# A change to a kernel

A Trainium2 kernel in Tile for eight cores. Each change is traced through the code before it is run; then its result is given, and at the end why.

## The inputs

From the reference program:

~~~python
D_MODEL = 2048
BATCH = 1
SEQ = 512
DEPTH = 1
N_MIXERS = 2
GRID_W = 64
N_HEADS = 16
HEAD_DIM = D_MODEL // N_HEADS
WIN_H_MAX = 8
WIN_W = 16
CONV_WIDTH = 31
D_FF = 4 * D_MODEL
N_CONV_LAYERS = (DEPTH + N_MIXERS - 1) // N_MIXERS
N_NA_LAYERS = DEPTH // N_MIXERS
NORM_EPS = 1e-5
kernel_name = "hybrid_conformer_natten_encoder"
_drawn_inputs = setup_float32
def setup_float32(seed: int = 0) -> dict:
    key = jax.random.key(0)
    ks = jax.random.split(key, 24)
    def nrm(k, shape, scale):
        return jax.random.normal(k, shape, jnp.float32) * scale
    d = D_MODEL
    return {
        "x": nrm(ks[0], (BATCH, SEQ, d), 1.0),
        "norm_mix_g": 1.0 + nrm(ks[1], (DEPTH, d), 0.02),
        "norm_ffn_g": 1.0 + nrm(ks[2], (DEPTH, d), 0.02),
        "final_norm_g": 1.0 + nrm(ks[3], (d,), 0.02),
        "conv_w_pw1": nrm(ks[4], (N_CONV_LAYERS, d, 2 * d), d ** -0.5),
        "conv_b_pw1": nrm(ks[5], (N_CONV_LAYERS, 2 * d), 0.02),
        "conv_w_dw": nrm(ks[6], (N_CONV_LAYERS, CONV_WIDTH, d), CONV_WIDTH ** -0.5),
        "conv_b_dw": nrm(ks[7], (N_CONV_LAYERS, d), 0.02),
        "conv_ln_g": 1.0 + nrm(ks[8], (N_CONV_LAYERS, d), 0.02),
        "conv_ln_b": nrm(ks[9], (N_CONV_LAYERS, d), 0.02),
        "conv_w_pw2": nrm(ks[10], (N_CONV_LAYERS, d, d), d ** -0.5),
        "conv_b_pw2": nrm(ks[11], (N_CONV_LAYERS, d), 0.02),
        "na_w_qkv": nrm(ks[12], (N_NA_LAYERS, d, 3 * d), d ** -0.5),
        "na_b_qkv": nrm(ks[13], (N_NA_LAYERS, 3 * d), 0.02),
        "na_rpb": nrm(ks[14], (N_NA_LAYERS, N_HEADS, 2 * WIN_H_MAX - 1, 2 * WIN_W - 1), 0.1),
        "na_w_o": nrm(ks[15], (N_NA_LAYERS, d, d), d ** -0.5),
        "na_b_o": nrm(ks[16], (N_NA_LAYERS, d), 0.02),
        "ffn_w_up": nrm(ks[17], (DEPTH, d, D_FF), d ** -0.5),
        "ffn_w_down": nrm(ks[18], (DEPTH, D_FF, d), D_FF ** -0.5),
    }
def setup_float32(seed=0):
    import zlib
    import numpy as np
    out = dict(_drawn_inputs(seed))
    spreads = {}
    factors = {'norm_mix_g': 4.394,
     'norm_ffn_g': 3.32,
     'final_norm_g': 8.683,
     'conv_b_pw1': 4.394,
     'conv_ln_g': 4.199,
     'conv_ln_b': 4.88,
     'conv_b_pw2': 3.203,
     'conv_b_dw': 7.13}
    for name, (base, spread) in spreads.items():
        noise = np.random.default_rng([zlib.crc32(name.encode()), seed]).standard_normal(out[name].shape)
        drawn = base * np.exp(spread * noise) if base else spread * noise
        out[name] = __import__('jax').numpy.asarray(drawn.astype(out[name].dtype))
    for name, factor in factors.items():
        out[name] = (out[name] * factor).astype(out[name].dtype)
    return out
def setup_inputs():
    return {k: jnp.asarray(v).astype(jnp.bfloat16) for k, v in setup_float32(0).items()}
~~~

## The kernel

This version passes the check below.

~~~python
from contextlib import ExitStack
import concourse.bass as bass
from concourse import masks, mybir
BF = mybir.dt.bfloat16
F32 = mybir.dt.float32
I32 = mybir.dt.int32
ALU = mybir.AluOpType
ACT = mybir.ActivationFunctionType
ENG = mybir.EngineType
AX = mybir.AxisListType
R8 = ("core_a", "core_b", "hbm")
G8 = [list(range(8))]
T, D, FF = 512, 2048, 8192
EPS = 1e-5
MAGIC = float(0x5F3759DF)
LO, NT = (0, 240), (240, 272)
SBLK = ((0, 112), (0, 128, 144))
def input_shard_spec():
    return {
        "x": (None, None, R8),
        "norm_mix_g": (None, R8),
        "conv_w_dw": (None, None, R8),
        "conv_b_dw": (None, R8),
        "conv_ln_g": (None, R8),
        "conv_ln_b": (None, R8),
        "conv_w_pw2": (None, None, R8),
        "conv_b_pw2": (None, R8),
        "norm_ffn_g": (None, R8),
        "final_norm_g": (R8,),
        "ffn_w_up": (None, None, R8),
        "ffn_w_down": (None, None, R8),
    }
def kernel(tc, ins, outs):
    nc = tc.nc
    V, S, P, TE, SP = nc.vector, nc.scalar, nc.gpsimd, nc.tensor, nc.sync
    out = outs[0][0]
    x = ins["x"][0]
    sync_dep = mybir.DependencyInfo(mybir.DependencyClass.Sync, mybir.DependencyReason.DATA)
    def gate(dma, inst):
        tc.add_manual_dep(dma.ins, inst.ins.name, sync_dep, reason="paces a weights load")
    def rsqrt(pool, v, n, tag, scale=1.0, bias=0.0):
        hx = pool.tile([128, n], F32, name=f"hx_{tag}")
        y = pool.tile([128, n], F32, name=f"y_{tag}")
        t = pool.tile([128, n], F32, name=f"t_{tag}")
        if scale == 1.0 and bias == 0.0:
            z = v
        else:
            zt = pool.tile([128, n], F32, name=f"z_{tag}")
            z = zt[:]
            V.tensor_scalar(out=z, in0=v, scalar1=scale, scalar2=bias, op0=ALU.mult, op1=ALU.add)
        V.tensor_scalar(out=y[:].bitcast(I32), in0=z.bitcast(I32), scalar1=-0.5, scalar2=MAGIC, op0=ALU.mult, op1=ALU.add)
        V.tensor_scalar(out=hx[:], in0=v, scalar1=0.5 * scale, scalar2=0.5 * bias, op0=ALU.mult, op1=ALU.add)
        for _ in range(2):
            if n == 1:
                V.tensor_scalar(out=t[:], in0=y[:], scalar1=y[:, 0:1], scalar2=hx[:, 0:1], op0=ALU.mult, op1=ALU.mult)
            else:
                V.tensor_tensor(out=t[:], in0=y[:], in1=y[:], op=ALU.mult)
                V.tensor_tensor(out=t[:], in0=t[:], in1=hx[:], op=ALU.mult)
            V.scalar_tensor_tensor(out=y[:], in0=t[:], scalar=1.5, in1=y[:], op0=ALU.subtract, op1=ALU.mult)
        return y
    es = ExitStack()
    with es:
        per = es.enter_context(tc.sbuf_pool(name="per", bufs=1))
        wk = es.enter_context(tc.sbuf_pool(name="wk", bufs=2))
        psm = es.enter_context(tc.psum_pool(name="psm", bufs=4))
        pst = es.enter_context(tc.psum_pool(name="pst", bufs=2))
        psc = es.enter_context(tc.psum_pool(name="psc", bufs=2))
        up = [per.tile([128, 16, 256], BF, name=f"up{j}") for j in range(4)]
        dn = [per.tile([128, 8, 2, 256], BF, name=f"dn{j}") for j in range(4)]
        h_all = [[per.tile([128, 8, NT[h]], BF, name=f"ha{h}{c}") for c in range(2)] for h in range(2)]
        ss_all = per.tile([128, 8, 4], F32, name="ssa")
        hnat = per.tile([128, 4, 256], BF, name="hnat")
        r2sq = per.tile([128, 4], F32, name="r2sq")
        gfin = per.tile([128, 256], BF, name="gfin")
        ident = per.tile([128, 128], BF, name="ident")
        s_all = [None, [per.tile([128, 8, NT[1]], BF, name=f"sa1{c}") for c in range(2)]]
        st_all = [per.tile([128, 8, 2, 2 * len(SBLK[h])], F32, name=f"sta{h}") for h in range(2)]
        pw2 = per.tile([128, 16, 256], BF, name="pw2")
        xTr = per.tile([128, 2, 512], BF, name="xTr")
        xTbg = per.tile([128, 2, 512], BF, name="xTbg")
        hb = per.tile([128, 2, 512], BF, name="hb")
        identf = per.tile([128, 128], F32, name="identf")
        ones1 = per.tile([128, 1], BF, name="ones1")
        prm = per.tile([128, 12], F32, name="prm")
        bg5 = per.tile([128, 2], F32, name="bg5")
        bpg = per.tile([128, 2], F32, name="bpg")
        y = [per.tile([128, 2, NT[h]], BF, name=f"y{h}") for h in range(2)]
        sq = [per.tile([128, 2, NT[h]], BF, name=f"sq{h}") for h in range(2)]
        early = tc.sbuf_pool(name="early", bufs=1)
        ep = early.__enter__()
        s_all[0] = [ep.tile([128, 8, NT[0]], BF, name=f"sa0{c}") for c in range(2)]
        xs = [ep.tile([128, 2, 256], BF, name=f"xs{h}") for h in range(2)]
        xT = [[ep.tile([128, 8, 256], BF, name=f"xT{h}{c}") for c in range(2)] for h in range(2)]
        xg = [[ep.tile([128, 256], BF, name=f"xg{h}{c}") for c in range(2)] for h in range(2)]
        ssx_all = ep.tile([128, 8, 4], F32, name="ssxa")
        rB = ep.tile([128, 512], F32, name="rB")
        w1 = [ep.tile([128, 8, 2, 256], BF, name=f"w1_{c}") for c in range(2)]
        MD = [ep.tile([128, 34, 64], BF, name=f"MD{c}") for c in range(4)]
        U = ep.tile([128, 2, 2, 272], BF, name="U")
        onesr = ep.tile([1, 256], BF, name="onesr")
        wz = ep.tile([128, 512], BF, name="wz")
        grow = ep.tile([2, 128], BF, name="grow")
        prows = ep.tile([12, 128], BF, name="prows")
        wrow = ep.tile([62, 2, 64], BF, name="wrow")
        bd_row = ep.tile([1, 4, 64], BF, name="bd_row")
        bd2 = ep.tile([1, 4, 2, 64], BF, name="bd2")
        gm = ep.tile([128, 2], F32, name="gm")
        man = tc.manual_schedule(engines={ENG.PE, ENG.DVE, ENG.Activation, ENG.SP, ENG.Pool})
        man.__enter__()
        S.dma_start(out=grow[:], in_=ins["norm_mix_g"][0].rearrange("(c f) -> c f", f=128))
        for h in range(2):
            SP.dma_start(out=xs[h][:], in_=x[256 * h:256 * h + 256, :].rearrange("(b p) d -> p b d", p=128))
        pid = SP.partition_id()
        c0 = pid * 256
        masks.make_identity(nc, ident[:])
        wdv = ins["conv_w_dw"][0].rearrange("t (c j f) -> (t c) j f", c=2, j=2)
        def load_param(e, i):
            nm = ("conv_ln_g", "conv_ln_b", "conv_b_pw2", "norm_ffn_g")[i]
            e.dma_start(out=prows[4 + 2 * i:6 + 2 * i, :], in_=ins[nm][0].rearrange("(c f) -> c f", f=128))
        V.memset(wz[:], 0.0)
        warm = wk.tile([128, 1], F32, name="warm")
        V.memset(warm[:], 0.0)
        S.activation(warm[:], warm[:], ACT.Silu)
        load_param(S, 3)
        load_param(S, 2)
        S.dma_start(out=bd_row[:], in_=ins["conv_b_dw"].rearrange("o (c f) -> o c f", f=64))
        V.memset(U[:], 0.0)
        Tt = ep.tile([128, 2, 2, 34], BF, name="Tt")
        V.memset(Tt[:], 0.0)
        V.memset(ones1[:], 1.0)
        V.memset(onesr[:], 1.0)
        i64 = ep.tile([128, 64], BF, name="i64")
        V.tensor_tensor(out=i64[:], in0=ident[:, 0:64], in1=ident[:, 64:128], op=ALU.add)
        V.tensor_copy(identf[:], ident[:])
        w1v = ins["conv_w_pw1"][0].rearrange("(r c p) (g n) -> p c r g n", c=2, p=128, g=2)
        def load_w1(c, rr, g, after=None):
            d = SP.dma_start(out=w1[c][:, 4 * rr:4 * rr + 4, g, :], in_=w1v[:, c, 4 * rr:4 * rr + 4, g, bass.ds(c0, 256)])
            if after is not None:
                gate(d, after)
        load_w1(0, 0, 1)
        b1 = ins["conv_b_pw1"][0].rearrange("(g n) -> g n", g=2)
        for g in range(2):
            SP.dma_start(out=prows[2 * g:2 * g + 2, :], in_=b1[g, bass.ds(c0, 256)].rearrange("(c f) -> c f", f=128))
        pw2v = ins["conv_w_pw2"][0].rearrange("(k p) n -> p k n", p=128)
        upv = ins["ffn_w_up"][0].rearrange("(k p) n -> p k n", p=128)
        dnv = ins["ffn_w_down"][0].rearrange("(r m p) n -> p r m n", p=128, m=8)
        pieces = []
        for q in range(4):
            ks = slice(4 * q, 4 * q + 4)
            pieces.append((pw2[:, ks, :], pw2v[:, ks, :]))
        for j in range(4):
            for q in range(4):
                ks = slice(4 * q, 4 * q + 4)
                pieces.append((up[j][:, ks, :], upv[:, ks, 256 * j:256 * j + 256]))
        for j in range(4):
            for m in range(2):
                for q in range(2):
                    rs = slice(4 * q, 4 * q + 4)
                    pieces.append((dn[j][:, rs, m, :], dnv[:, rs, 2 * j + m, :]))
        pieces.append((gfin[:], ins["final_norm_g"][:].unsqueeze(0).to_broadcast([128, 256])))
        def feed(after, n=1):
            for _ in range(min(n, len(pieces))):
                o, i = pieces.pop(0)
                gate(SP.dma_start(out=o, in_=i), after)
        pace = {"on": False, "cols": 0}
        def tick(inst, n):
            if pace["on"]:
                pace["cols"] += n
                if pace["cols"] >= 1700:
                    pace["cols"] = 0
                    feed(inst)
        b_a, b_g, ln_g, ln_b, b_p2, g_f = (prm[:, 2 * a:2 * a + 2] for a in range(6))
        def warm_pe(n):
            for _ in range(n):
                wp = psc.tile([128, 512], F32, name="bc")
                TE.matmul(wp[:], wz[:, 0:128], wz[:], start=True, stop=True)
        def mix_gain():
            pp = pst.tile([128, 2], BF, name="tr")
            TE.transpose(pp[:], grow[:], ident[0:2, 0:2])
            V.tensor_copy(gm[:], pp[:])
        def params():
            pp = pst.tile([128, 12], BF, name="tr")
            TE.transpose(pp[:], prows[:], ident[0:12, 0:12])
            V.tensor_copy(prm[:], pp[:])
            V.tensor_scalar(out=bg5[:], in0=b_g, scalar1=0.5, scalar2=None, op0=ALU.mult)
            V.tensor_tensor(out=bpg[:], in0=b_p2, in1=g_f, op=ALU.mult)
        def taps():
            pw = psc.tile([64, 2, 62], F32, name="bc")
            for j in range(2):
                TE.matmul(pw[:, j, :], wrow[:, j, :], ident[0:62, 0:62], start=True, stop=True)
            for q in range(2):
                V.tensor_scalar(
                    out=Tt[64 * q:64 * q + 64, :, :, 2 - q:33 - q].rearrange("p c j t -> p j t c"),
                    in0=pw[:].rearrange("p j (t c) -> p j t c", c=2),
                    scalar1=0.5, scalar2=None, op0=ALU.mult)
        def tap_matrix(cj, e):
            e.tensor_tensor(
                out=MD[cj][:], in0=i64[:].unsqueeze(1).to_broadcast([128, 34, 64]),
                in1=Tt[:, cj // 2, cj % 2, :].unsqueeze(2).to_broadcast([128, 34, 64]), op=ALU.mult)
        def x_half(h):
            tp = pst.tile([128, 2, 256], BF, name="tr")
            for c in range(2):
                for b in range(2):
                    TE.transpose(tp[:, c, 128 * b:128 * b + 128], xs[h][:, b, 128 * c:128 * c + 128], ident[:])
            return tp
        def x_half_out(h, tp):
            for c in range(2):
                l = V.tensor_scalar(out=xg[h][c][:], in0=tp[:, c, :], scalar1=gm[:, c:c + 1], scalar2=None, op0=ALU.mult)
                first = l if c == 0 else first
            S.copy(xTr[:, :, 256 * h:256 * h + 256], tp[:])
            return first
        def send(cc, sem, dst, src):
            inc = cc.remote_dma_broadcast_einops(dst, src, remote_sem=sem, repeat="R p f -> S p R f")
            cc.wait_inc(sem, inc, acquire=[dst])
        def x_stats(h):
            for b in range(2):
                scr = wk.tile([128, 256], BF, name="scr2", bufs=1)
                S.activation(scr[:], xs[h][:, b, :], ACT.Square, accum_out=ssx[:, 2 * h + b:2 * h + b + 1])
        def x_scale():
            v = wk.tile([128, 4], F32, name="xv")
            V.tensor_reduce(out=v[:], in_=ssx_all[:].rearrange("p r s -> p s r"), axis=AX.X, op=ALU.add)
            return rsqrt(wk, v[:], 4, "x", 1.0 / D, EPS)
        def x_scale_rows(r):
            bt = psc.tile([128, 512], F32, name="bc")
            for b in range(4):
                TE.transpose(bt[:, 128 * b:128 * b + 128], r[:, b:b + 1].to_broadcast([128, 128]), identf[:])
            S.copy(rB[:], bt[:])
        def proj_mm(a, h, g, co, c, first, last, rr=None):
            ps = a[2 * co + 1 - g]
            for r in (range(8) if rr is None else range(4 * rr, 4 * rr + 4)):
                l = TE.matmul(ps[:], w1[c][:, r, g, co * 128:co * 128 + 128], xT[h][c][:, r, :],
                              start=(first and r == 0), stop=(last and r == 7))
                tick(l, 256)
        def glu_gate(a, h, co):
            gp = a[2 * co]
            rb = rB[:, 256 * h:256 * h + 256]
            tg = wk.tile([128, 256], F32, name="tg")
            V.tensor_tensor(out=tg[:], in0=gp[:], in1=rb, op=ALU.mult)
            S.activation(tg[:], tg[:], ACT.Tanh, bias=bg5[:, co:co + 1], scale=0.5)
            th = wk.tile([128, 256], F32, name="th")
            S.activation(th[:], tg[:], ACT.Copy, bias=1.0)
            return th
        def glu_out(a, h, co, th):
            ap = a[2 * co + 1]
            rb = rB[:, 256 * h:256 * h + 256]
            ar = wk.tile([128, 256], F32, name="ar")
            V.tensor_tensor(out=ar[:], in0=ap[:], in1=rb, op=ALU.mult)
            i0 = 8 + h * 128
            for j in range(2):
                for q in range(2):
                    V.scalar_tensor_tensor(
                        out=U[64 * q:64 * q + 64, co, j, i0:i0 + 128], in0=ar[64 * j:64 * j + 64, q:256:2],
                        scalar=b_a[64 * j:64 * j + 64, co:co + 1],
                        in1=th[64 * j:64 * j + 64, q:256:2], op0=ALU.add, op1=ALU.mult)
        def conv_mm(h, c):
            n = NT[h] // 2
            cv = psm.tile([128, 2, n], F32, name="mm")
            for j in range(2):
                cj = 2 * c + j
                TE.matmul(cv[:, j, :], bd2[:, cj, :, :], onesr[:, 0:n], start=True, stop=False)
                for d in range(17):
                    o = LO[h] // 2 + d
                    last = TE.matmul(cv[:, j, :], MD[cj][:, 2 * d:2 * d + 2, :], U[:, c, j, o:o + n], start=False, stop=(d == 16))
                    tick(last, n)
            return cv
        def conv_out(h, c, cv):
            for j in range(2):
                js = slice(64 * j, 64 * j + 64)
                for p in range(2):
                    o = y[h][js, c, 1 - p:NT[h]:2]
                    i = cv[64 * p:64 * p + 64, j, :]
                    if j == 0:
                        V.tensor_copy(o, i)
                    else:
                        S.copy(o, i)
                V.tensor_tensor(out=sq[h][js, c, :], in0=y[h][js, c, :], in1=y[h][js, c, :], op=ALU.mult)
        def stats(h, cc, sem):
            nb = len(SBLK[h])
            sp_ = pst.tile([128, 2, 2 * nb], F32, name="tr")
            for c in range(2):
                for i, src in enumerate((y[h], sq[h])):
                    for b, t0 in enumerate(SBLK[h]):
                        TE.matmul(sp_[:, c, nb * i + b:nb * i + b + 1], src[:, c, t0:t0 + 128], ones1[:], start=True, stop=True)
            ss = wk.tile([128, 2, 2 * nb], F32, name=f"stl{h}")
            V.tensor_scalar(out=ss[:], in0=sp_[:], scalar1=1.0 / D, scalar2=None, op0=ALU.mult)
            inc = cc.remote_dma_broadcast_einops(st_all[h][:], ss[:], remote_sem=sem, repeat="R p c f -> S p R c f")
            cc.wait_inc(sem, inc, acquire=[st_all[h][:]])
        def ln_stats(h):
            nb = len(SBLK[h])
            e = wk.tile([128, 2 * nb], F32, name=f"lnE{h}")
            first = V.tensor_reduce(out=e[:], in_=st_all[h][:].rearrange("p r c s -> p s (r c)"), axis=AX.X, op=ALU.add)
            v = wk.tile([128, nb], F32, name=f"lnV{h}")
            V.tensor_tensor(out=v[:], in0=e[:, 0:nb], in1=e[:, 0:nb], op=ALU.mult)
            V.tensor_tensor(out=v[:], in0=e[:, nb:2 * nb], in1=v[:], op=ALU.subtract)
            V.tensor_scalar(out=v[:], in0=v[:], scalar1=0.0, scalar2=EPS, op0=ALU.max, op1=ALU.add)
            r = rsqrt(wk, v[:], nb, f"ln{h}")
            mr = wk.tile([128, nb], F32, name=f"lnM{h}")
            V.tensor_tensor(out=mr[:], in0=e[:, 0:nb], in1=r[:], op=ALU.mult)
            return r, mr
        def ln_apply(h, r, mr, cc, sems):
            bc = []
            for src in (r, mr):
                bt = psc.tile([128, 272], F32, name="bc")
                for b, t0 in enumerate(SBLK[h]):
                    TE.transpose(bt[:, t0:t0 + 128], src[:, b:b + 1].to_broadcast([128, 128]), identf[:])
                bc.append(bt)
            for c in range(2):
                t1 = wk.tile([128, NT[h]], F32, name="t1")
                V.tensor_tensor(out=t1[:], in0=y[h][:, c, :], in1=bc[0][:, 0:NT[h]], op=ALU.mult)
                V.tensor_tensor(out=t1[:], in0=t1[:], in1=bc[1][:, 0:NT[h]], op=ALU.subtract)
                sl = wk.tile([128, NT[h]], BF, name="sl")
                S.activation(sl[:], t1[:], ACT.Silu, bias=ln_b[:, c:c + 1], scale=ln_g[:, c:c + 1])
                send(cc, sems[c], s_all[h][c][:], sl[:])
        def pw2_mm(h):
            ps = [psm.tile([128, NT[h]], F32, name="mm") for _ in range(2)]
            for c in range(2):
                for m in range(2):
                    for r in range(8):
                        l = TE.matmul(ps[m][:], pw2[:, 2 * r + c, 128 * m:128 * m + 128], s_all[h][c][:, r, :],
                                      start=(c == 0 and r == 0), stop=(c == 1 and r == 7))
                        tick(l, NT[h])
            return ps
        def pw2_out(h, ps, cc, sems):
            lo, hi = LO[h], LO[h] + NT[h]
            for m in range(2):
                hg = wk.tile([128, NT[h]], BF, name="hg")
                V.scalar_tensor_tensor(out=hg[:], in0=ps[m][:], scalar=g_f[:, m:m + 1], in1=xTbg[:, m, lo:hi],
                                       op0=ALU.mult, op1=ALU.add)
                send(cc, sems[m], h_all[h][m][:], hg[:])
            for m in range(2):
                V.scalar_tensor_tensor(out=hb[:, m, lo:hi], in0=ps[m][:], scalar=b_p2[:, m:m + 1], in1=xTr[:, m, lo:hi],
                                       op0=ALU.add, op1=ALU.add)
        def h_natural(b, ssl):
            tp = pst.tile([128, 256], BF, name="tr")
            for m in range(2):
                TE.transpose(tp[:, 128 * m:128 * m + 128], hb[:, m, 128 * b:128 * b + 128], ident[:])
            V.tensor_copy(hnat[:, b, :], tp[:])
            scr = wk.tile([128, 256], BF, name="scr2", bufs=1)
            S.activation(scr[:], tp[:], ACT.Square, accum_out=ssl[:, b:b + 1])
        def x_residual():
            for m in range(2):
                S.activation(xTbg[:, m, :], xTr[:, m, :], ACT.Identity, bias=bpg[:, m:m + 1], scale=g_f[:, m:m + 1])
        def up_mm(h, m, c, ps):
            for r in range(8):
                l = TE.matmul(ps[:], up[m // 2][:, 2 * r + c, 128 * (m % 2):128 * (m % 2) + 128], h_all[h][c][:, r, :],
                              start=(c == 0 and r == 0), stop=(c == 1 and r == 7))
            return l
        def up_out(h, ps):
            rl = wk.tile([128, NT[h]], BF, name="rl")
            S.activation(rl[:], ps[:], ACT.Relu)
            fs = wk.tile([128, NT[h]], BF, name="fs", bufs=4)
            V.tensor_tensor(out=fs[:], in0=rl[:], in1=rl[:], op=ALU.mult)
            return fs
        def up_tile(h):
            return psm.tile([128, NT[h]], F32, name="mm")
        ssx = wk.tile([128, 4], F32, name="ssx")
        with tc.collective(replica_groups=G8, sems=11, stream="a",
                           shared_outs=[t[:] for hh in xT for t in hh] + [t[:] for t in s_all[0] + h_all[0]]
                           + [t[:] for t in st_all] + [ssx_all[:]]) as cc:
            sm = cc.sems
            P.dma_start(out=wrow[:], in_=wdv)
            for i in range(2):
                load_param(P, i)
            warm_pe(5)
            mix_gain()
            x_stats(0)
            l = x_half_out(0, x_half(0))
            for rr, g in ((0, 0), (1, 1), (1, 0)):
                load_w1(0, rr, g, l)
            for rr in range(2):
                for g in (1, 0):
                    load_w1(1, rr, g)
            send(cc, sm[0], xT[0][0][:], xg[0][0][:])
            x_stats(1)
            send(cc, sm[2], ssx_all[:], ssx[:])
            send(cc, sm[1], xT[0][1][:], xg[0][1][:])
            tp1 = x_half(1)
            warm_pe(3)
            taps()
            warm_pe(6)
            tap_matrix(2, P)
            tap_matrix(0, V)
            V.tensor_copy(bd2[:], bd_row[:].unsqueeze(2).to_broadcast([1, 4, 2, 64]))
            x_half_out(1, tp1)
            send(cc, sm[3], xT[1][0][:], xg[1][0][:])
            send(cc, sm[4], xT[1][1][:], xg[1][1][:])
            tap_matrix(3, P)
            a = [psm.tile([128, 256], F32, name="mm") for _ in range(4)]
            for rr in range(2):
                for g in (1, 0):
                    for co in range(2):
                        proj_mm(a, 0, g, co, 0, True, False, rr)
            r = x_scale()
            tap_matrix(1, V)
            x_scale_rows(r)
            params()
            pace["on"] = True
            for co in range(2):
                for rr in range(2):
                    for g in (1, 0):
                        proj_mm(a, 0, g, co, 1, False, True, rr)
            glu_out(a, 0, 0, glu_gate(a, 0, 0))
            x_residual()
            cv0 = conv_mm(0, 0)
            glu_out(a, 0, 1, glu_gate(a, 0, 1))
            conv_out(0, 0, cv0)
            cv1 = conv_mm(0, 1)
            conv_out(0, 1, cv1)
            a = [psm.tile([128, 256], F32, name="mm") for _ in range(4)]
            proj_mm(a, 1, 1, 0, 0, True, False)
            stats(0, cc, sm[5])
            proj_mm(a, 1, 1, 0, 1, False, True)
            th = glu_gate(a, 1, 0)
            for c in range(2):
                proj_mm(a, 1, 0, 0, c, c == 0, c == 1)
            r, mr = ln_stats(0)
            glu_out(a, 1, 0, th)
            for c in range(2):
                proj_mm(a, 1, 1, 1, c, c == 0, c == 1)
            ln_apply(0, r, mr, cc, sm[6:8])
            th = glu_gate(a, 1, 1)
            pace["on"] = False
            for c in range(2):
                proj_mm(a, 1, 0, 1, c, c == 0, c == 1)
            glu_out(a, 1, 1, th)
            cv0 = conv_mm(1, 0)
            conv_out(1, 0, cv0)
            pace["on"] = True
            ps = pw2_mm(0)
            pace["on"] = False
            pw2_out(0, ps, cc, sm[8:10])
            cv1 = conv_mm(1, 1)
            conv_out(1, 1, cv1)
            ups = [up_tile(0), up_tile(0)]
            up_mm(0, 0, 0, ups[0])
            stats(1, cc, sm[10])
        early.__exit__(None, None, None)
        fpool = es.enter_context(tc.sbuf_pool(name="fpool", bufs=1))
        f = [fpool.tile([128, 8, 512], BF, name=f"f{m}") for m in range(8)]
        fin = [up[b][:].rearrange("p k n -> p (k n)")[:, 0:2064].bitcast(F32).rearrange("p (r f) -> p r f", r=8) for b in range(4)]
        with tc.collective(replica_groups=G8, sems=21, stream="b",
                           shared_outs=[t[:] for t in f] + [ss_all[:]]
                           + [t[:] for t in s_all[1] + h_all[1]]) as cc:
            sm = cc.sems
            def send_f(h, m, fs):
                send(cc, sm[h * 8 + m], f[m][:, :, LO[h]:LO[h] + NT[h]], fs[:])
            up_mm(0, 1, 0, ups[1])
            for m in range(8):
                if m < 2:
                    u = ups[m]
                else:
                    u = up_tile(0)
                    up_mm(0, m, 0, u)
                if m == 3:
                    ln_apply(1, r, mr, cc, sm[17:19])
                l = up_mm(0, m, 1, u)
                send_f(0, m, up_out(0, u))
                if m in (0, 1, 6, 7):
                    feed(l, 1)
                if m == 0:
                    r, mr = ln_stats(1)
                if m == 5:
                    ps = pw2_mm(1)
                    pw2_out(1, ps, cc, sm[19:21])
            ssl = wk.tile([128, 4], F32, name="ssl")
            ups = [up_tile(1), up_tile(1)]
            for m in range(2):
                up_mm(1, m, 0, ups[m])
            for m in range(8):
                if m < 2:
                    u = ups[m]
                else:
                    u = up_tile(1)
                    up_mm(1, m, 0, u)
                l = up_mm(1, m, 1, u)
                send_f(1, m, up_out(1, u))
                feed(l, 1 if m < 6 else len(pieces))
                if m < 4:
                    h_natural(m, ssl)
                if m == 3:
                    send(cc, sm[16], ss_all[:], ssl[:])
            V.tensor_reduce(out=r2sq[:], in_=ss_all[:].rearrange("p r s -> p s r"), axis=AX.X, op=ALU.add)
            V.tensor_scalar(out=r2sq[:], in0=r2sq[:], scalar1=1.0 / D, scalar2=EPS, op0=ALU.mult, op1=ALU.add)
            V.reciprocal(r2sq[:], r2sq[:])
        epst = wk.tile([128, 1], F32, name="epst")
        V.memset(epst[:], EPS)
        root = wk.tile([128, 1], F32, name="root")
        S.activation(root[:], epst[:], ACT.Sqrt)
        fin3 = [up[3][:].rearrange("p k n -> p (k n)")[:, 2048 * i:2048 * i + 1024].bitcast(F32).rearrange("p (r f) -> p r f", r=8)
                for i in range(2)]
        sf3 = per.tile([128, 8, 2], F32, name="sf3")
        with tc.collective(replica_groups=G8, sems=6, stream="a", shared_outs=fin[0:3] + fin3 + [sf3[:]]) as cc:
            sm = cc.sems
            def inv_rms(ss):
                sf = wk.tile([128, 1], F32, name="sf")
                V.tensor_reduce(out=sf[:], in_=ss, axis=AX.X, op=ALU.add)
                rt = wk.tile([128, 1], F32, name="rt")
                S.activation(rt[:], sf[:], ACT.Sqrt, bias=epst[:, 0:1], scale=1.0 / D)
                rf = wk.tile([128, 1], F32, name="rf")
                V.reciprocal(rf[:], rt[:])
                return rf
            def down(ps, b, lo, hi):
                for m in range(8):
                    for r in range(8):
                        TE.matmul(ps[:], f[m][:, r, 128 * b:128 * b + 128], dn[m // 2][:, r, m % 2, lo:hi],
                                  start=(m == 0 and r == 0), stop=(m == 7 and r == 7))
            for b in range(3):
                ps = psm.tile([128, 256], F32, name="mm")
                down(ps, b, 0, 256)
                h2 = wk.tile([128, 256], F32, name="h2")
                V.scalar_tensor_tensor(out=h2[:], in0=ps[:], scalar=r2sq[:, b:b + 1], in1=hnat[:, b, :],
                                       op0=ALU.mult, op1=ALU.add)
                msg = wk.tile([128, 129], F32, name="msg")
                scr = wk.tile([128, 256], BF, name="scr2", bufs=1)
                S.activation(scr[:], h2[:], ACT.Square, accum_out=msg[:, 128:129])
                V.tensor_tensor(out=msg[:, 0:128].bitcast(BF), in0=h2[:], in1=gfin[:], op=ALU.mult)
                send(cc, sm[b], fin[b], msg[:])
                rf = inv_rms(fin[b][:, :, 128:129].rearrange("p r s -> p s r"))
                ot = wk.tile([128, 8, 256], BF, name="scr")
                ov = out[128 * b:128 * b + 128, :].rearrange("p (r f) -> p r f", r=8)
                V.tensor_scalar(out=ot[:], in0=fin[b][:, :, 0:128].bitcast(BF), scalar1=rf[:, 0:1], scalar2=None, op0=ALU.mult)
                SP.dma_start(out=ov, in_=ot[:])
            b = 3
            sq3 = wk.tile([128, 2], F32, name="sq3")
            for hf in range(2):
                lo, hi = 128 * hf, 128 * hf + 128
                ps = psm.tile([128, 128], F32, name="mm")
                down(ps, b, lo, hi)
                h2 = wk.tile([128, 128], F32, name="h2")
                V.scalar_tensor_tensor(out=h2[:], in0=ps[:], scalar=r2sq[:, b:b + 1], in1=hnat[:, b, lo:hi],
                                       op0=ALU.mult, op1=ALU.add)
                scr = wk.tile([128, 256], BF, name="scr2", bufs=1)
                S.activation(scr[:, 0:128], h2[:], ACT.Square, accum_out=sq3[:, hf:hf + 1])
                msg = wk.tile([128, 64], F32, name="msg3")
                V.tensor_tensor(out=msg[:].bitcast(BF), in0=h2[:], in1=gfin[:, lo:hi], op=ALU.mult)
                if hf == 1:
                    send(cc, sm[5], sf3[:], sq3[:])
                send(cc, sm[3 + hf], fin3[hf], msg[:])
            rf = inv_rms(sf3[:].rearrange("p r s -> p (r s)"))
            ot = wk.tile([128, 8, 256], BF, name="scr")
            ov = out[128 * b:128 * b + 128, :].rearrange("p (r f) -> p r f", r=8)
            V.tensor_scalar(out=ot[:, :, 0:128], in0=fin3[0].bitcast(BF), scalar1=rf[:, 0:1], scalar2=None, op0=ALU.mult)
            V.tensor_scalar(out=ot[:, 0:4, 128:256], in0=fin3[1][:, 0:4, :].bitcast(BF), scalar1=rf[:, 0:1], scalar2=None, op0=ALU.mult)
            S.activation(ot[:, 4:8, 128:256], fin3[1][:, 4:8, :].bitcast(BF), ACT.Copy, scale=rf[:, 0:1])
            SP.dma_start(out=ov[:, 0:4, :], in_=ot[:, 0:4, :])
            S.dma_start(out=ov[:, 4:8, :], in_=ot[:, 4:8, :])
        man.__exit__(None, None, None)
~~~

## The check

Each version is built for the chip and then run in the instruction-level simulator with its race detector on. The run must end, and the outputs must be finite and agree with the reference within bounds. A version can fail by a data race, a semaphore race, a deadlock, NaN or inf, wrong values, a read of memory that it has not written, or a refusal by the build. The simulator fills memory that was never written with NaN and refuses most reads of bytes that still belong to an earlier tile. Tile gives a tile its slot at its first write; tiles of one tag take their slots in the order in which the code first writes them, while other ready work may be reordered; a deadlock over slots is found when the kernel is built.

## Change 1, to the kernel above

~~~diff
--- before.py
+++ after.py
@@ -95,15 +95,15 @@
         ssx_all = ep.tile([128, 8, 4], F32, name="ssxa")
         rB = ep.tile([128, 512], F32, name="rB")
         w1 = [ep.tile([128, 8, 2, 256], BF, name=f"w1_{c}") for c in range(2)]
-        MD = [ep.tile([128, 34, 64], BF, name=f"MD{c}") for c in range(4)]
-        U = ep.tile([128, 2, 2, 272], BF, name="U")
+        MD = [ep.tile([128, 2, 36, 32], BF, name=f"MD{c}") for c in range(4)]
+        U = ep.tile([128, 2, 4, 136], BF, name="U")
         onesr = ep.tile([1, 256], BF, name="onesr")
-        wz = ep.tile([128, 512], BF, name="wz")
+        wz = hb[:].rearrange("p m t -> p (m t)")[:, 0:512]
         grow = ep.tile([2, 128], BF, name="grow")
         prows = ep.tile([12, 128], BF, name="prows")
-        wrow = ep.tile([62, 2, 64], BF, name="wrow")
-        bd_row = ep.tile([1, 4, 64], BF, name="bd_row")
-        bd2 = ep.tile([1, 4, 2, 64], BF, name="bd2")
+        wrow = ep.tile([62, 4, 32], BF, name="wrow")
+        bd_row = ep.tile([1, 8, 32], BF, name="bd_row")
+        bd2 = ep.tile([1, 8, 4, 32], BF, name="bd2")
         gm = ep.tile([128, 2], F32, name="gm")
         man = tc.manual_schedule(engines={ENG.PE, ENG.DVE, ENG.Activation, ENG.SP, ENG.Pool})
         man.__enter__()
@@ -113,24 +113,25 @@
         pid = SP.partition_id()
         c0 = pid * 256
         masks.make_identity(nc, ident[:])
-        wdv = ins["conv_w_dw"][0].rearrange("t (c j f) -> (t c) j f", c=2, j=2)
+        wdv = ins["conv_w_dw"][0].rearrange("t (c j f) -> (t c) j f", c=2, j=4)
         def load_param(e, i):
             nm = ("conv_ln_g", "conv_ln_b", "conv_b_pw2", "norm_ffn_g")[i]
             e.dma_start(out=prows[4 + 2 * i:6 + 2 * i, :], in_=ins[nm][0].rearrange("(c f) -> c f", f=128))
-        V.memset(wz[:], 0.0)
+        V.memset(wz, 0.0)
         warm = wk.tile([128, 1], F32, name="warm")
         V.memset(warm[:], 0.0)
         S.activation(warm[:], warm[:], ACT.Silu)
         load_param(S, 3)
         load_param(S, 2)
-        S.dma_start(out=bd_row[:], in_=ins["conv_b_dw"].rearrange("o (c f) -> o c f", f=64))
+        S.dma_start(out=bd_row[:], in_=ins["conv_b_dw"].rearrange("o (c f) -> o c f", f=32))
         V.memset(U[:], 0.0)
-        Tt = ep.tile([128, 2, 2, 34], BF, name="Tt")
+        Tt = ep.tile([128, 2, 4, 36], BF, name="Tt")
         V.memset(Tt[:], 0.0)
         V.memset(ones1[:], 1.0)
         V.memset(onesr[:], 1.0)
-        i64 = ep.tile([128, 64], BF, name="i64")
-        V.tensor_tensor(out=i64[:], in0=ident[:, 0:64], in1=ident[:, 64:128], op=ALU.add)
+        i32 = ep.tile([128, 32], BF, name="i32")
+        for q in range(4):
+            V.tensor_copy(i32[32 * q:32 * q + 32, :], ident[32 * q:32 * q + 32, 32 * q:32 * q + 32])
         V.tensor_copy(identf[:], ident[:])
         w1v = ins["conv_w_pw1"][0].rearrange("(r c p) (g n) -> p c r g n", c=2, p=128, g=2)
         def load_w1(c, rr, g, after=None):
@@ -166,14 +167,14 @@
         def tick(inst, n):
             if pace["on"]:
                 pace["cols"] += n
-                if pace["cols"] >= 1700:
+                if pace["cols"] >= 1500:
                     pace["cols"] = 0
                     feed(inst)
         b_a, b_g, ln_g, ln_b, b_p2, g_f = (prm[:, 2 * a:2 * a + 2] for a in range(6))
         def warm_pe(n):
             for _ in range(n):
                 wp = psc.tile([128, 512], F32, name="bc")
-                TE.matmul(wp[:], wz[:, 0:128], wz[:], start=True, stop=True)
+                TE.matmul(wp[:], wz[:, 0:128], wz, start=True, stop=True)
         def mix_gain():
             pp = pst.tile([128, 2], BF, name="tr")
             TE.transpose(pp[:], grow[:], ident[0:2, 0:2])
@@ -185,18 +186,21 @@
             V.tensor_scalar(out=bg5[:], in0=b_g, scalar1=0.5, scalar2=None, op0=ALU.mult)
             V.tensor_tensor(out=bpg[:], in0=b_p2, in1=g_f, op=ALU.mult)
         def taps():
-            pw = psc.tile([64, 2, 62], F32, name="bc")
-            for j in range(2):
+            pw = psc.tile([32, 4, 62], F32, name="bc")
+            for j in range(4):
                 TE.matmul(pw[:, j, :], wrow[:, j, :], ident[0:62, 0:62], start=True, stop=True)
-            for q in range(2):
-                V.tensor_scalar(
-                    out=Tt[64 * q:64 * q + 64, :, :, 2 - q:33 - q].rearrange("p c j t -> p j t c"),
-                    in0=pw[:].rearrange("p j (t c) -> p j t c", c=2),
-                    scalar1=0.5, scalar2=None, op0=ALU.mult)
+            for q in range(4):
+                o = Tt[32 * q:32 * q + 32, :, :, 4 - q:35 - q].rearrange("p c j t -> p j t c")
+                i = pw[:].rearrange("p j (t c) -> p j t c", c=2)
+                if q % 2:
+                    S.activation(o, i, ACT.Copy, scale=0.5)
+                else:
+                    V.tensor_scalar(out=o, in0=i, scalar1=0.5, scalar2=None, op0=ALU.mult)
         def tap_matrix(cj, e):
+            c, j = cj // 2, 2 * (cj % 2)
             e.tensor_tensor(
-                out=MD[cj][:], in0=i64[:].unsqueeze(1).to_broadcast([128, 34, 64]),
-                in1=Tt[:, cj // 2, cj % 2, :].unsqueeze(2).to_broadcast([128, 34, 64]), op=ALU.mult)
+                out=MD[cj][:], in0=i32[:].unsqueeze(1).unsqueeze(1).to_broadcast([128, 2, 36, 32]),
+                in1=Tt[:, c, j:j + 2, :].unsqueeze(3).to_broadcast([128, 2, 36, 32]), op=ALU.mult)
         def x_half(h):
             tp = pst.tile([128, 2, 256], BF, name="tr")
             for c in range(2):
@@ -237,43 +241,47 @@
             tg = wk.tile([128, 256], F32, name="tg")
             V.tensor_tensor(out=tg[:], in0=gp[:], in1=rb, op=ALU.mult)
             S.activation(tg[:], tg[:], ACT.Tanh, bias=bg5[:, co:co + 1], scale=0.5)
-            th = wk.tile([128, 256], F32, name="th")
-            S.activation(th[:], tg[:], ACT.Copy, bias=1.0)
-            return th
+            return tg
         def glu_out(a, h, co, th):
-            ap = a[2 * co + 1]
-            rb = rB[:, 256 * h:256 * h + 256]
             ar = wk.tile([128, 256], F32, name="ar")
-            V.tensor_tensor(out=ar[:], in0=ap[:], in1=rb, op=ALU.mult)
-            i0 = 8 + h * 128
-            for j in range(2):
-                for q in range(2):
-                    V.scalar_tensor_tensor(
-                        out=U[64 * q:64 * q + 64, co, j, i0:i0 + 128], in0=ar[64 * j:64 * j + 64, q:256:2],
-                        scalar=b_a[64 * j:64 * j + 64, co:co + 1],
-                        in1=th[64 * j:64 * j + 64, q:256:2], op0=ALU.add, op1=ALU.mult)
+            V.tensor_tensor(out=ar[:], in0=a[2 * co + 1][:], in1=rB[:, 256 * h:256 * h + 256], op=ALU.mult)
+            V.tensor_scalar(out=ar[:], in0=ar[:], scalar1=b_a[:, co:co + 1], scalar2=None, op0=ALU.add)
+            un = wk.tile([128, 4, 64], BF, name="un")
+            V.scalar_tensor_tensor(out=un[:].rearrange("p q i -> p i q"), in0=th[:].rearrange("p (i q) -> p i q", q=4), scalar=1.0,
+                                   in1=ar[:].rearrange("p (i q) -> p i q", q=4), op0=ALU.add, op1=ALU.mult)
+            i0 = 4 + h * 64
+            for j in range(4):
+                for q in range(4):
+                    o = U[32 * q:32 * q + 32, co, j, i0:i0 + 64]
+                    i = un[32 * j:32 * j + 32, q, :]
+                    if q < 2:
+                        V.tensor_copy(o, i)
+                    else:
+                        S.copy(o, i)
         def conv_mm(h, c):
-            n = NT[h] // 2
-            cv = psm.tile([128, 2, n], F32, name="mm")
-            for j in range(2):
-                cj = 2 * c + j
-                TE.matmul(cv[:, j, :], bd2[:, cj, :, :], onesr[:, 0:n], start=True, stop=False)
-                for d in range(17):
-                    o = LO[h] // 2 + d
-                    last = TE.matmul(cv[:, j, :], MD[cj][:, 2 * d:2 * d + 2, :], U[:, c, j, o:o + n], start=False, stop=(d == 16))
+            n = NT[h] // 4
+            cv = psm.tile([128, 4, n], F32, name="mm")
+            for j in range(4):
+                TE.matmul(cv[:, j, :], bd2[:, 4 * c + j, :, :], onesr[:, 0:n], start=True, stop=False)
+                for d in range(9):
+                    o = LO[h] // 4 + d
+                    last = TE.matmul(cv[:, j, :], MD[2 * c + j // 2][:, j % 2, 4 * d:4 * d + 4, :], U[:, c, j, o:o + n],
+                                     start=False, stop=(d == 8))
                     tick(last, n)
             return cv
         def conv_out(h, c, cv):
-            for j in range(2):
-                js = slice(64 * j, 64 * j + 64)
-                for p in range(2):
-                    o = y[h][js, c, 1 - p:NT[h]:2]
-                    i = cv[64 * p:64 * p + 64, j, :]
-                    if j == 0:
+            for j in range(4):
+                js = slice(32 * j, 32 * j + 32)
+                for p in range(4):
+                    o = y[h][js, c, p:NT[h]:4]
+                    i = cv[96 - 32 * p:128 - 32 * p, j, :]
+                    if j % 2 == 0:
                         V.tensor_copy(o, i)
                     else:
                         S.copy(o, i)
-                V.tensor_tensor(out=sq[h][js, c, :], in0=y[h][js, c, :], in1=y[h][js, c, :], op=ALU.mult)
+                if j % 2:
+                    js = slice(32 * j - 32, 32 * j + 32)
+                    V.tensor_tensor(out=sq[h][js, c, :], in0=y[h][js, c, :], in1=y[h][js, c, :], op=ALU.mult)
         def stats(h, cc, sem):
             nb = len(SBLK[h])
             sp_ = pst.tile([128, 2, 2 * nb], F32, name="tr")
@@ -311,18 +319,15 @@
                 sl = wk.tile([128, NT[h]], BF, name="sl")
                 S.activation(sl[:], t1[:], ACT.Silu, bias=ln_b[:, c:c + 1], scale=ln_g[:, c:c + 1])
                 send(cc, sems[c], s_all[h][c][:], sl[:])
-        def pw2_mm(h):
+        def pw2_stage(h, cc, sems):
+            lo, hi = LO[h], LO[h] + NT[h]
             ps = [psm.tile([128, NT[h]], F32, name="mm") for _ in range(2)]
-            for c in range(2):
-                for m in range(2):
+            for m in range(2):
+                for c in range(2):
                     for r in range(8):
                         l = TE.matmul(ps[m][:], pw2[:, 2 * r + c, 128 * m:128 * m + 128], s_all[h][c][:, r, :],
                                       start=(c == 0 and r == 0), stop=(c == 1 and r == 7))
                         tick(l, NT[h])
-            return ps
-        def pw2_out(h, ps, cc, sems):
-            lo, hi = LO[h], LO[h] + NT[h]
-            for m in range(2):
                 hg = wk.tile([128, NT[h]], BF, name="hg")
                 V.scalar_tensor_tensor(out=hg[:], in0=ps[m][:], scalar=g_f[:, m:m + 1], in1=xTbg[:, m, lo:hi],
                                        op0=ALU.mult, op1=ALU.add)
@@ -380,7 +385,7 @@
             warm_pe(6)
             tap_matrix(2, P)
             tap_matrix(0, V)
-            V.tensor_copy(bd2[:], bd_row[:].unsqueeze(2).to_broadcast([1, 4, 2, 64]))
+            V.tensor_copy(bd2[:], bd_row[:].unsqueeze(2).to_broadcast([1, 8, 4, 32]))
             x_half_out(1, tp1)
             send(cc, sm[3], xT[1][0][:], xg[1][0][:])
             send(cc, sm[4], xT[1][1][:], xg[1][1][:])
@@ -426,9 +431,8 @@
             cv0 = conv_mm(1, 0)
             conv_out(1, 0, cv0)
             pace["on"] = True
-            ps = pw2_mm(0)
+            pw2_stage(0, cc, sm[8:10])
             pace["on"] = False
-            pw2_out(0, ps, cc, sm[8:10])
             cv1 = conv_mm(1, 1)
             conv_out(1, 1, cv1)
             ups = [up_tile(0), up_tile(0)]
@@ -460,8 +464,7 @@
                 if m == 0:
                     r, mr = ln_stats(1)
                 if m == 5:
-                    ps = pw2_mm(1)
-                    pw2_out(1, ps, cc, sm[19:21])
+                    pw2_stage(1, cc, sm[19:21])
             ssl = wk.tile([128, 4], F32, name="ssl")
             ups = [up_tile(1), up_tile(1)]
             for m in range(2):
~~~

### Trace

Step 1. Hunks in diff order.
- Tiles: `MD` becomes [128,2,36,32], `U` [128,2,4,136], `wz` becomes a view of `hb`, and `wrow`, `bd_row`, `bd2` are regrouped into 32-channel pieces.
- Setup: `wdv` takes j=4, `Tt` becomes [128,2,4,36], and `i32` replaces `i64`.
- `tick`: threshold 1700 becomes 1500. `warm_pe` reads the view.
- `taps`: four quadrants, with odd q on ScalarE. `tap_matrix` uses 3 free dims.
- `glu_gate` returns `tg`. `glu_out` goes through the new tag `un`, then 16 copies into `U`.
- `conv_mm` runs 4 j by 9 d. `conv_out` runs 4 j by 4 p.
- `pw2_mm` and `pw2_out` merge into `pw2_stage` with m outermost. The `bd2` broadcast and call sites follow.

Step 2. SBUF space, per partition, tiles rounded up to 32 B.
- Growth: MD +1024, wz −1024, Tt +288, i64 to i32 −64, bd2 +1024, tag `th` −2048, tag `un` +1024. Net +224.
- `per`: up and dn 65536, h_all 16384, s_all[1] 8704, pw2 8192, xTr, xTbg and hb 6144, y and sq 4096, hnat 2048, the rest about 2304. Total about 113408.
- `wk`: about 26944, with `scr` 8192, t1 2176, fs 2176, and tg, ar and h2 2048 each.
- `early`: xT 16384, w1 16384, MD 18432, s_all[0] 7680, U 2176, xs, xg, rB and bd2 2048 each, the rest about 3056. Total about 71840.
- The sum is about 212192. The Trainium skill's SBUF page gives 224 KiB less 16 KiB of descriptor scratch, 212992. About 800 B remain. That is tight but fits; any hidden builder constant would have to exceed this margin. `fpool` needs 65536 in place of `early`, which is less.

Step 3. Does `wz` as a view of `hb` get read before it is written, or overwritten early? `V.memset(wz, 0.0)` writes flat columns 0..511, that is `hb[:, 0, :]`. `warm_pe` reads only those columns. The next writer is `V.scalar_tensor_tensor(out=hb[:, m, lo:hi]` in `pw2_stage`, which overwrites long after the warm matmuls; both go through the one tile `hb`, so the WAR dependency is tracked. `h_natural` reads m=0,1 over columns 0..511, and the two `pw2_stage` calls cover 0..239 and 240..511. No zero is left behind.

Step 4. `taps`. `wdv` is [(t c)=62, 4, 32]; channel = 128c+32j+f. `pw` [32,4,62] F32 is 992 B, one bank; four start/stop groups run one after another, so each clearing of bits hits only finished groups. For q=0 the destination is 4:35, for q=3 it is 1:32, 31 long each and inside 36. The source view is [32,4,31,2] and matches the destination. Destination partitions 0, 32, 64, 96 are quadrant starts. ScalarE and VectorE read one bank of `pw`, which the PSUM page calls a collision if simultaneous. Both accesses name one tile, and Tile orders same-bank pairs of two engines. `S.activation(o, i, ACT.Copy, scale=0.5)` gives the same halving as the VectorE form. `V.memset(Tt[:], 0.0)` precedes and supplies the remaining zeros.

Step 5. `tap_matrix`. `i32` rows are written by four [32,32] copies of ident's diagonal blocks, so `i32[32q+c, c]`=1. The broadcast gives [128,2,36,32] on all three operands, with strides 0,0,1 for in0 and 36,1,0 for in1. That is three free dims, matching the three 3-D patterns the Trainium skill names for tensor_tensor. Calls with cj=0..3 give c=cj//2 and j=0 or 2. Both Pool and VectorE operands are in SBUF. All four `MD` are written before `conv_mm`.

Step 6. `glu_out` and the layout of `U`. `tg` holds tanh; `(th + 1.0) * ar` with `ar` already biased equals the old product. `un[p,q,i]` holds time 4i+q. The copies put channel 32j+c into `U[32q+c, co, j, 4+64h+i]`. Index k therefore means time 4k−16+q. For h=0 indices 4..67 are filled, for h=1 68..131; 0..3 and 132..135 stay zero from `V.memset(U[:], 0.0)`. Live `tg` tiles number at most two, so `bufs=2` holds.

Step 7. `conv_mm` with numbers. Lhs block a at depth d carries tap s=4d+a−4+q, and column i reads time LO+4i+4d−16+q. Output time = input time − s + 15 = LO+4i+3−a. Phase p therefore lies at a=3−p, partitions 96−32p, exactly `cv[96 - 32 * p:128 - 32 * p, j, :]`.
- First trip h=0, d=0: U 0..59. Last, d=8: 8..67, all from half 0.
- Middle, h=1, d=4: 64..131. Last, h=1, d=8: 68..135, inside 136.
- Tap indices reach at most 34, and d covers 0..35, so every tap is used once.
- `bd2[:, 4c+j]` matches the 32-channel chunk order; K=1, M=128. `cv` is at most 4·68·4=1088 B, within a bank. The four groups in it are opened and closed in sequence, so `first_mm` of one does not touch an open sum.

Step 8. `conv_out`. `p:240:4` gives 60 and `p:272:4` gives 68, equal to n. Even j goes to VectorE and odd j to ScalarE, from one bank that Tile serialises. The square at j=1 covers rows 0..63 and at j=3 rows 64..127, after both writers in code order; the dependency on ScalarE's rows is tracked. All of `y` and `sq` is written.

Step 9. Is every weight piece issued before its reader, now that the tick counts changed? Order: 4 pw2, 16 up, 16 dn, 1 gfin.
- 32 ticks of 256: a feed every 6, so 5 feeds, remainder 512.
- conv(0,0), 36 ticks of 60: a feed at tick 17 (1532), then 1140 left. conv(0,1): feeds at ticks 6 and 31, remainder 300. Total 8.
- Second projection, 48 counted ticks: a feed at 5 (1580), then 7 more, remainder 256. Total 16.
- pw2, 32 ticks of 240: a feed at 6, then 13, 20, 27. Total 20.

Twenty is exactly pw2 plus all of `up`, before `up_mm(0, 0, 0, ups[0])`. The old threshold also gave 20 (4+5+7+4). Stage b then feeds 4+6 and the remainder through `len(pieces)`, so all of `dn` and `gfin` precede `down`. Nothing is read unwritten.

Step 10. `pw2_stage`. Each `ps[m]` runs c=0,1 and r=0..7 with one start and one stop, in its own bank. `hg` of m=0 reads `ps[0]` while PE fills `ps[1]`, another bank. First writes remain ps[0], ps[1], and two of four `psm` slots suffice because the earlier `cv` and `u` are consumed by code before them. `send` still uses sems[0] then sems[1] once each. The m=0 send needs only m=0 matmuls, and PE's m=1 work needs only `s_all`, so no cycle appears. The engine that `wait_inc` occupies is not printed.

Step 11. Forecast. The riskiest new access is the conv read of `U` at index 135 paired with the reversed phase; `o = LO[h] // 4 + d` and `cv[96 - 32 * p:128 - 32 * p, j, :]` close it. The feed count lands on exactly the needed 20. The residual doubts are the roughly 800 B of SBUF margin and the build rules for the three-dim operands. A pass is the likely outcome.

Verdict before the run: it passes the check (chance of passing: 88 in 100).

### Result

The version passed the check.

## Why change 1 passed

A near version read memory that it had not written, or went out of bounds:

~~~text
concourse.bass_interp.WorkerFailure: Worker process crashed during simulation: 1 (exit code 1), 2 (exit code 1), 3 (exit code 1), 4 (exit code 1), 5 (exit code 1), 6 (exit code 1), 7 (exit code 1)
Worker 1 raised RuntimeError: Attempt to read data for sbuf tensor up3_112 (id: 9) accessed memory that's uninitialized
(The other workers' errors are in this exception's `raised`, and on stderr.)
~~~

From that version to this one:

~~~diff
--- before.py
+++ after.py
@@ -168,5 +168,5 @@
             if pace["on"]:
                 pace["cols"] += n
-                if pace["cols"] >= 1700:
+                if pace["cols"] >= 1500:
                     pace["cols"] = 0
                     feed(inst)
~~~

The weak place is the weight pacing. `tick` issues weight loads by counted matmul columns, and the new `conv_mm` counts only 60 columns per matmul in half 0, against 120 before. The line that keeps it right is `if pace["cols"] >= 1500:`.

Recounted at 1500, the feeds are 5 in the counted first projection, 3 in the half-0 convolutions, 8 in the second projection and 4 in `pw2_stage(0, ...)`: 20 in all. That is the 4 `pw2` pieces and all 16 `up` pieces.

At 1700, as in the near version, they are 4, 3, 6 and 4: 17 in all. `if m in (0, 1, 6, 7)` adds two before m reaches 6, giving 19, so the last `up` piece, `up[3]` rows 12 to 15, is not yet issued. `up_mm(0, m, 0, u)` at m=6 reads `up[m // 2]`, which is `up3`, and reaches row 12 at r=6. `feed(l, 1)` for m=6 stands after that read in code order. The message names `up3_112` as uninitialized, which fits.

The rule comes from the code and the message: a load must be issued before its reader in program order. The old kernel's 1700 was safe because its wider convolution ticks gave 4+5+7+4 = 20.

On a chip. No chip run of this version is shown, and a pass in the simulator leaves that open.

The trace in hindsight. The forecast was right. Step 9 decided it, and its counts (20 at 1500; 4+5+7+4 before) recompute. Step 11's "exactly the needed 20" is false: two stage-b feeds precede the m=6 read of `up3`, so 18 would do; the near version's 17 is one short. Step 2's "the rest about 3056" is false: the `early` remainder is 2592, which is what its correct total of 71840 contains.

Step 9 never counted the new convolution at the old 1700, so it did not see why the edit was needed. Step 10 rested on an unprinted point about `wait_inc`; by default it holds no engine. The result settles the doubts about the 800 B margin and the three-dim operands for this build and simulator.

To carry over. When a change alters how many columns each matmul reports to a pacing counter, recount the loads issued at the threshold and check that each piece is issued before its first reader in code order.
